# A change to a kernel

A Trainium2 kernel in Tile. Each change is traced through the code before it is run; then its result is given, and at the end why.

## The inputs

From the reference program:

~~~python
D_MODEL = 2048
BATCH = 1
SEQ = 256
DEPTH = 1
D_MIX = D_MODEL
HEAD_DIM = 64
NSA_HEADS = 16
NSA_KV_GROUPS = 2
NSA_REP = NSA_HEADS // NSA_KV_GROUPS
NSA_WIDTH = NSA_HEADS * HEAD_DIM
KV_WIDTH = NSA_KV_GROUPS * HEAD_DIM
CMP_BLOCK = 32
CMP_STRIDE = 16
CMP_HIDDEN = 256
SEL_BLOCK = 64
SEL_TOPK = 16
WINDOW = 512
Q_BLOCK = 128
FORCED_SCORE = 1.0e4
SSM_WIDTH = D_MIX - NSA_WIDTH
SSM_HEADDIM = 64
SSM_HEADS = SSM_WIDTH // SSM_HEADDIM
SSM_GROUPS = 4
SSM_REP = SSM_HEADS // SSM_GROUPS
SSM_STATE = 128
CONV_WIDTH = 4
CHUNK = 256
XBC_WIDTH = SSM_WIDTH + 2 * SSM_GROUPS * SSM_STATE
ROPE_THETA = 500000.0
ROT_DIM = HEAD_DIM // 4
N_EXPERT_GROUPS = 4
EXPERTS_PER_GROUP = 8
N_EXPERTS = N_EXPERT_GROUPS * EXPERTS_PER_GROUP
EXPERT_TOPK = 2
D_EXPERT = 512
MOE_BLOCK = 128
DEEPNORM_ALPHA = (2 * DEPTH) ** 0.25
DEEPNORM_BETA = (8 * DEPTH) ** -0.25
NORM_EPS = 1e-5
PROJ_WIDTHS = (NSA_WIDTH, 6 * KV_WIDTH, 3 * NSA_HEADS, SSM_WIDTH, XBC_WIDTH, SSM_HEADS)
~~~

## The kernel

This version passes the check below. Parts that the changes do not touch are left out, as marked.

~~~python
import math
from contextlib import ExitStack
import numpy as np
import concourse.bass as bass
import concourse.tile as tile
from concourse import mybir
from concourse._compat import with_exitstack
F32 = mybir.dt.float32
F32R = mybir.dt.float32r
BF16 = mybir.dt.bfloat16
I32 = mybir.dt.int32
AF = mybir.ActivationFunctionType
OP = mybir.AluOpType
X = mybir.AxisListType.X
PSUM = bass.MemoryType.PSUM
P = 128
T = 256
D = 2048
KT = D // P
NEG = -1.0e30
ALPHA = 2.0 ** 0.25
EPS = 1e-5
TINY = float(np.finfo(np.float32).tiny)
INV_FREQ = (np.float32(500000.0) ** (-np.arange(0, 16, 2, dtype=np.float32) / np.float32(16))).astype(np.float32)
# ... lines 25 to 27 left out
MAGIC = 12582912.0
NE = 32
CAP = 64
FE = 512
NBLK = 7
RAW = ("A", "B")
SPLIT = ("C", "D", "E")
XT_HI, XT_LO = (10, 11), "ACC"
QS, DXU = "F", "F"
KS = 16
YN, QHL = "G", ("G", 20)
XBC = (19, 20)
XTOK = (19, 20)
EARLY, CMP = 16, 19
CW1 = ("F", "G")
KHL = 20
ZS = 16
YS_HI, YS_LO = 10, 11
HP = (10, 11)
RT = 19
XGS = 19
RING = ((20, 16), "F", "H", "I", "G", "A", "B", "E", "C", "D", "ACC")
WORK = 23
CHUNKS = ["a", "kv", "q0", "q1", "x0", "x1", "x2", "x3", "z0", "z1"]
COLUMNS = [("conv_w", 64), ("conv_b", 16), ("ssm_norm_w", 8), ("cmp_k_b1", 2), ("cmp_v_b1", 2),
           ("cmp_k_pe", 16), ("cmp_v_pe", 16), ("ln1_g", 16), ("ln1_b", 16)]
def bcast_rows(ap, n=P):
    return bass.AP(tensor=ap.tensor, offset=ap.offset, ap=[[0, n]] + [list(d) for d in ap.ap])
@with_exitstack
def block_kernel(ctx: ExitStack, tc: tile.TileContext, I: dict, out: bass.AP):
    nc = tc.nc
    pe, dve, act, pool = nc.tensor, nc.vector, nc.scalar, nc.gpsimd
    consts = ctx.enter_context(tc.tile_pool(name="consts", bufs=1))
    big = ctx.enter_context(tc.tile_pool(name="big", bufs=1))
    ps = ctx.enter_context(tc.tile_pool(name="ps", bufs=1, space=PSUM))
    ctx.enter_context(tc.manual_schedule())
    BANKS = {"acc": 3, "s": 2, "t": 2, "o": 1}
    def bank(tag, name, dt=F32):
        return ps.tile([P, 512], dt, name=name, tag=tag, bufs=BANKS[tag])
    extra = {}
    def slot(i, name, dt=F32):
        if isinstance(i, str):
            return (extra[0] if i in "HI" else big).tile([P, 4096], dt, name=name, tag=f"d{i}")
        return (extra[0] if i > 20 else big).tile([P, 2048], dt, name=name, tag=f"s{i}")
    def halves(t):
        return [t[:, :2048], t[:, 2048:]]
    def f(ap):
        return ap.bitcast(F32)
    x_raw = [slot(XTOK[h], f"xraw{h}") for h in range(2)]
    def load_x(c):
        nc.sync.dma_start(x_raw[c // 2][:, 1024 * (c % 2):1024 * (c % 2) + 1024], I["x_t"][c])
    early = slot(EARLY, "early")
    ident = consts.tile([P, P], F32, name="ident")
    dve.memset(ident, 1.0)
    pool.affine_select(ident, ident, pattern=[[1, P]], compare_op=OP.is_equal, fill=0.0, base=0,
                       channel_multiplier=-1)
    fctx = ExitStack()
    fr = fctx.enter_context(tc.tile_pool(name="front", bufs=1))
    wk = fctx.enter_context(tc.tile_pool(name="fwork", bufs=2))
    pos_i = fr.tile([P, 2], I32, name="pos_i")
    nc.scalar.dma_start(pos_i, I["positions"][0].rearrange("(a p) -> p a", p=P))
    posc_i = fr.tile([16, 1], I32, name="posc_i")
# ... lines 90 to 92 left out
    heads = fr.tile([P, 48], F32, name="heads")
    dtb, nega, dsk = [heads[:, 16 * j:16 * j + 16] for j in range(3)]
    columns = fr.tile([P, 284], F32, name="columns")
    pcol, cw2v = columns[:, :156], columns[:, 156:].rearrange("p (k c) -> p k c", k=2)
    off, at = {}, 0
# ... lines 98 to 100 left out
    def load_small():
        nc.scalar.dma_start(heads, bcast_rows(I["heads"]))
        nc.scalar.dma_start(columns, I["columns"])
    def load_small2():
        nc.sync.dma_start(ln1.rearrange("p j k -> p (j k)"), I["ln1_pk"])
    identb = fr.tile([P, P], BF16, name="identb")
    identr = fr.tile([P, P], F32R, name="identr")
    maskb = fr.tile([P, P], BF16, name="maskb")
# ... lines 109 to 116 left out
    tri = fr.tile([P, T], F32, name="tri")
# ... lines 118 to 120 left out
    cm01 = fr.tile([P, 2, 16], F32, name="cm01")
# ... lines 122 to 124 left out
    blockm = fr.tile([P, 8], F32, name="blockm")
# ... lines 126 to 142 left out
    ones = consts.tile([P, P], F32, name="ones")
    dve.memset(ones, 1.0)
    onesb = consts.tile([P, P], BF16, name="onesb")
    dve.memset(onesb, 1.0)
    strictb = consts.tile([P, P], BF16, name="strictb")
# ... lines 148 to 150 left out
    epsc = consts.tile([P, 1], F32, name="epsc")
    dve.memset(epsc, EPS)
    slots = consts.tile([P, P], F32, name="slots")
    pool.iota(slots, pattern=[[1, P]], base=1, channel_multiplier=0, allow_small_or_imprecise_dtypes=True)
    desc = consts.tile([P, NE], F32, name="desc")
    pool.iota(desc, pattern=[[-1, NE]], base=NE, channel_multiplier=0, allow_small_or_imprecise_dtypes=True)
    bi = consts.tile([P, 8], F32, name="bi")
    pool.iota(bi, pattern=[[1, 8]], base=0, channel_multiplier=0, allow_small_or_imprecise_dtypes=True)
    ln1 = consts.tile([P, 2, KT], F32, name="ln1")
    dve.tensor_copy(identb, ident)
    dve.tensor_copy(identr, ident)
    cmneg = fr.tile([P, 2, 16], F32, name="cmneg")
    dve.tensor_scalar(cmneg, cm01, -1.0, -NEG, op0=OP.add, op1=OP.mult)
    ohr = fr.tile([64, 16], F32R, name="ohr")
# ... lines 165 to 167 left out
    NP = len(pieces)
    raws, splits = {}, {}
    def load(i):
        if i >= NP:
            return
        n, w, k4 = pieces[i]
        if i % 2 == 0:
            raws["t"] = halves(slot(RAW[i // 2 % 2], f"raw{i}"))
        t = raws["t"][i % 2][:, :4 * w]
        nc.sync.dma_start(t, I["w_a"][i] if n == "a" else I["w_dense"][i - 4])
        raws[i] = t.rearrange("p (k c) -> p k c", k=4)
    def split(i, half=None):
        if i >= NP:
            return
# ... lines 182 to 184 left out
        hi, lo = splits[i]
# ... lines 186 to 197 left out
    def split_x(c):
        raw = x_raw[c // 2].rearrange("p (k t) -> p k t", t=T)
        for j in range(2):
            k = slice(4 * (c % 2) + 2 * j, 4 * (c % 2) + 2 * j + 2)
            hi = xh[c // 2][:, k]
            act.copy(hi, raw[:, k])
            dve.tensor_tensor(xl[c // 2][:, k], raw[:, k], f(hi), op=OP.subtract)
    cw1, cw1t = [], {}
    def load_cw1(j):
        kv, h = j // 2, j % 2
        if h == 0:
            cw1.append([])
            cw1t[0] = halves(slot(CW1[kv], "cw1"))
        t = cw1t[0][h]
        nc.sync.dma_start(t, I["cmp_w1"][j])
        cw1[kv].append(t.rearrange("p (k c) -> p k c", c=256))
    cs = fr.tile([P, 2, 2, 8], F32, name="cs")
    csc = fr.tile([16, 1, 2, 8], F32, name="csc")
    def rope_table(tab, pos, n, cols, name):
        pf = fr.tile([n, cols, 1], F32, name=name + "_pf")
        dve.tensor_copy(pf[:, :, 0], pos)
        ang = wk.tile([n, cols, 2, 8], F32, name=name + "_ang", tag="qrt")
        for j in range(8):
            dve.tensor_scalar(ang[:, :, :, j], pf.to_broadcast([n, cols, 2]), float(INV_FREQ[j]), None, op0=OP.mult)
        k = wk.tile([n, cols, 2, 8], F32, name=name + "_k", tag="qrs")
# ... lines 223 to 233 left out
    def rope(dst, src, cos, sin, tmp):
        x1, x2 = src[..., 0:8], src[..., 8:16]
        dve.tensor_mul(tmp[..., 0:8], x2, sin)
        dve.tensor_mul(tmp[..., 8:16], x1, sin)
        dve.tensor_mul(dst[..., 0:8], x1, cos)
        dve.tensor_mul(dst[..., 8:16], x2, cos)
        dve.tensor_sub(dst[..., 0:8], dst[..., 0:8], tmp[..., 0:8])
        dve.tensor_add(dst[..., 8:16], dst[..., 8:16], tmp[..., 8:16])
    pacc = {}
    yh, yl = {}, {}
    def xk(tl, kt):
        return tl[kt // 8][:, kt % 8]
    def mm(i):
        n, w, k4 = pieces[i]
        hi, lo = splits.pop(i)
# ... lines 249 to 290 left out
    def half_done(i, n, last):
        split(i + 2, 1)
        if last and i < NP - 1:
            evac(n, 0, pacc[n][0])
        for fn, args in mid.get(i, []):
            fn(*args)
    cmp_ = {}
    gates = fr.tile([P, 2, 16, 3], F32, name="gates")
    dt = fr.tile([P, 2, 16], F32, name="dt")
    v_sb = fr.tile([P, 2, 2, P], F32, name="v_sb")
# ... lines 301 to 303 left out
    acc = {}
    stats = consts.tile([P, 2, 8, 6], F32, name="stats")
    def conv(q4, b, p):
        cw0, cb0 = off["conv_w"], off["conv_b"]
        col = lambda r, ct: pcol[:, r + ct:r + ct + 1]
        cts = [4 * q4 + 2 * b + j for j in range(2)]
        src = [p[:, j * T:(j + 1) * T] for j in range(2)]
        dst = [xbc[q4 // 2][:, ct % 8] for ct in cts]
        for j in range(2):
            act.activation(dst[j], src[j], AF.Identity, scale=col(cw0 + 48, cts[j]), bias=col(cb0, cts[j]))
        for s in (1, 2, 3):
            for j in range(2):
                dve.scalar_tensor_tensor(dst[j][:, s:], src[j][:, :T - s], col(cw0 + 16 * (3 - s), cts[j]),
                                         dst[j][:, s:], op0=OP.mult, op1=OP.add)
    def evac_q(n, a, pq):
        p = pq.rearrange("p (h d) -> p h d", d=64)
        if a == 0:
            qhl[n] = slot(QHL[int(n[1])], "qhl", F32R)[:, :2048].rearrange("p (a h u d) -> p a h u d", a=2, h=8, u=2)
        qr = wk.tile([P, 8, 64], F32, name="qr", tag="w2")
        act.activation(qr, p, AF.Copy, scale=0.125)
        tmp = wk.tile([P, 8, 16], F32, name="qrt")
        src = wk.tile([P, 8, 16], F32, name="qrs")
        dve.tensor_scalar(src, p[:, :, 0:16], 0.125, None, op0=OP.mult)
        rope(qr, src, cs[:, a, 0:1, :].to_broadcast([P, 8, 8]), cs[:, a, 1:2, :].to_broadcast([P, 8, 8]), tmp)
        qrs[n, a] = qr
    def split_q(n, a):
        qr, qh = qrs.pop((n, a)), qhl[n][:, a]
        act.copy(qh[:, :, 0], qr)
        dve.tensor_tensor(qh[:, :, 1], qr, f(qh[:, :, 0]), op=OP.subtract)
    def evac(n, a, pb):
# ... lines 334 to 340 left out
        elif n == "kv":
# ... lines 342 to 345 left out
            kr = wk.tile([P, 2, 2, 64], F32, name="kr", tag="w2")
            act.copy(kr, pk)
            dve.tensor_copy(v_sb[:, a], p[:, :, 1, :])
            tmp = wk.tile([P, 2, 2, 16], F32, name="krt", tag="qrt")
# ... lines 350 to 368 left out
        else:
# ... lines 370 to 373 left out
            else:
                dve.tensor_add(acc[a][:, s], acc[a][:, s], pb)
                for h in range(2):
                    dve.bn_stats(stats[:, a, 2 * c + h], acc[a][:, 512 * c + 256 * h:512 * c + 256 * h + 256])
    def final_sums(cut, a, p):
        h = cut.start // 256
        v = acc[a][:, 1536 + cut.start:1536 + cut.stop]
        dve.tensor_add(v, v, p)
        if h == 1 and a == 0:
            for b in range(2):
                sums_t(3, b, (0, 1))
        dve.bn_stats(stats[:, a, 6 + h], v)
    dta = fr.tile([P, 2, 16], F32, name="dta")
    nacs = fr.tile([P, 2, 16], F32, name="nacs")
    acr = fr.tile([64, T], F32R, name="acr")
    def gates_dt():
        gf = gates.rearrange("p a h c -> p (a h c)")
        act.activation(gf, gf, AF.Exp, scale=-1.0)
        dve.tensor_scalar(gf, gf, 1.0, None, op0=OP.add)
        dve.reciprocal(gf, gf)
        dneg = fr.tile([P, 2, 16], F32, name="dneg")
# ... lines 395 to 404 left out
    def decay_sums():
# ... lines 406 to 414 left out
        zero = wk.tile([64, T], F32, name="zero", tag="w1")
# ... lines 416 to 420 left out
    kcr = fr.tile([P, 2, 2, 16], F32R, name="kcr")
# ... lines 422 to 439 left out
    def cmp_hidden():
        ph = bank("t", "p_hid")[:, :256]
        for i in range(8):
            for kv in range(2):
                for j in range(2):
                    q = 32 * (2 * kv + j)
                    pe.matmul(ph[q:q + 32], kb[kv][:, 2 * i + j].rearrange("p g c -> p (g c)"),
                              cw1[kv][i // 4][:, (2 * i + j) % 8], start=(i == 0), stop=(i == 7),
                              skip_group_check=True)
        hs = wk.tile([P, 256], F32, name="hs", tag="w1")
        act.copy(hs, ph)
        cmp_[1] = hs
    def cmp_gelu():
# ... lines 453 to 457 left out
        for kv in range(2):
            b0 = off["cmp_k_b1" if kv == 0 else "cmp_v_b1"]
            ht = fr.tile([P, 2, 2, 16], F32, name=f"hidT{kv}")
# ... lines 461 to 465 left out
    def cmp_keys():
# ... lines 467 to 473 left out
        tmpc = fr.tile([16, 2, 16], F32, name="kct")
# ... lines 475 to 478 left out
    def cmp_keys_t():
        kc2 = cmp_[2]
        pkt = bank("t", "p_kct")[:, :32].rearrange("p (g c) -> p g c", g=2)
        for g in range(2):
            pe.transpose(pkt[:, g], kc2[:, g].rearrange("p u d -> p (u d)"), ident[:16, :16])
        dve.tensor_copy(kcr[:, :, 0], pkt)
        dve.tensor_tensor(kcr[:, :, 1], pkt, f(kcr[:, :, 0]), op=OP.subtract)
    vcb, pcT = {}, {}
    def cmp_values_rep(g):
        vcb["rep"] = wk.tile([P, 2, 8, 16], F32, name="rep", tag="w1")
        dve.tensor_copy(vcb["rep"], hidT[1][:, :, g, None, :].to_broadcast([P, 2, 8, 16]))
    def cmp_values(g):
        rep = vcb.pop("rep")
        vcb[g] = fr.tile([P, 8, 64], F32, name=f"vcb{g}")
        pvc = bank("t", "p_vc")[:, :64]
        for m in range(2):
            pe.matmul(pvc, rep[:, m].rearrange("p r c -> p (r c)"), cw2v[:, m], start=(m == 0), stop=(m == 1))
        dve.tensor_tensor(vcb[g], pvc[:, None, :].to_broadcast([P, 8, 64]),
                          blockm[:, :, None].to_broadcast([P, 8, 64]), op=OP.mult)
    ks_ = {}
    qs = {}
    def keys_t(a):
        if a == 0:
            ks_[0] = slot(KS, "kst", F32R).rearrange("p (h y g t) -> p h y g t", h=2, y=2, g=2)
        for h in range(2):
            pt = bank("t", "p_kt", F32R)
            for j in range(4):
                pe.transpose(pt[:, j * P:(j + 1) * P], khl[0][:, a, h, j].rearrange("p u d -> p (u d)"), identr)
            (act.copy if h else dve.tensor_copy)(
                ks_[0][:, h, :, :, a * P:(a + 1) * P], f(pt).rearrange("p (y g t) -> p y g t", y=2, g=2))
    def queries_t(half, a):
        if a == 0 and half == 0:
            for i, t in enumerate(halves(slot(QS, "qs", F32R))):
                qs[i] = t.rearrange("p (h t) -> p h t", t=T)
        for j in range(2):
            pt = bank("t", "p_qt", F32R)
            for h in range(4):
                pe.transpose(pt[:, h * P:(h + 1) * P], qhl[f"q{half}"][:, a, 4 * j + h].rearrange("p u d -> p (u d)"),
                             identr)
            (act.copy if j else dve.tensor_copy)(
                qs[half][:, 4 * j:4 * j + 4, a * P:(a + 1) * P], f(pt).rearrange("p (h t) -> p h t", h=4))
    def cmp_scores(g):
        for a in range(2):
            psc = bank("t", "p_sc")[:, :256].rearrange("p (h u c) -> p h u c", h=8, u=2)
            for h in range(8):
                pe.matmul(psc[:, h], qs[g][:, h, a * P:(a + 1) * P], kcr[:, g].rearrange("p u c -> p (u c)"),
                          start=True, stop=True)
            sc = wk.tile([P, 8, 16], F32, name="sc")
            dve.tensor_tensor(sc, psc[:, :, 0], cmneg[:, a, None, :].to_broadcast([P, 8, 16]), op=OP.add)
            dve.tensor_tensor(sc, sc, psc[:, :, 1], op=OP.add)
            scs[g, a] = sc
    def cmp_softmax(g, a):
        sc = scs[g, a]
        mx = wk.tile([P, 8], F32, name="scm")
# ... lines 533 to 536 left out
        sm = wk.tile([P, 8], F32, name="scs")
# ... lines 538 to 543 left out
    def cmp_probs_t(g):
        pt = bank("t", "p_pct")
        for a in range(2):
            pe.transpose(pt[:, a * P:(a + 1) * P], scs[g, a].rearrange("p h c -> p (h c)"), ident)
        pcT[g] = fr.tile([P, T], F32, name="pcT")
        act.copy(pcT[g], pt[:, :T])
    PR, PT = {}, {}
    def scores(h):
        g, hh = h // 8, h % 8
        pr = wk.tile([P, 2, 2, T], F32, name="pr")
        nm = wk.tile([P, 2, 2], F32, name="nm")
        sm = wk.tile([P, 2, 2], F32, name="sm")
# ... lines 556 to 573 left out
    def probs_t(h):
        pr = PR.pop(h)
        PT[h] = wk.tile([P, 2, 384], F32, name="pT")
        for y in range(2):
            pt = bank("t", "p_pt")[:, :384]
            pe.transpose(pt[:, 0:P], pr[:, 0, y, 0:P], ident)
            pe.transpose(pt[:, P:2 * P], pr[:, 1, y, 0:P], ident)
            pe.transpose(pt[:, 2 * P:3 * P], pr[:, 1, y, P:2 * P], ident)
            (act.copy if y else dve.tensor_copy)(PT[h][:, y], pt)
# ... lines 583 to 599 left out
    def xbc_silu(h):
        v = xbc[h].rearrange("p c t -> p (c t)")
        act.activation(v, v, AF.Silu)
    def xs_t(j, a):
        if j == 0 and a == 0:
            dxs, u2 = halves(slot(DXU, "dxu"))
            ssm["dxs"] = dxs.rearrange("p (a h d) -> p a h d", a=2, d=64)
            ssm["u2"] = u2.rearrange("p (c t) -> p c t", t=T)
        pt = bank("t", "p_xs")
        for i in range(4):
            pe.transpose(pt[:, i * P:(i + 1) * P], xbc[0][:, 4 * j + i, a * P:(a + 1) * P], ident)
        dve.tensor_tensor(ssm["dxs"][:, a, 8 * j:8 * j + 8], pt.rearrange("p (h d) -> p h d", d=64),
                          dt[:, a, 8 * j:8 * j + 8, None].to_broadcast([P, 8, 64]), op=OP.mult)
    def decays(i):
        g = i // 2
        if i % 2 == 0:
# ... lines 616 to 618 left out
            cbm = wk.tile([P, 384], F32, name="cbm", tag="pT")
# ... lines 620 to 626 left out
        dc = wk.tile([P, 2, 384], F32, name="dc", tag="pr")
# ... lines 628 to 637 left out
        py = bank("o", "p_y")[:, :T]
# ... lines 639 to 648 left out
    def z_silu(h):
        z = zs_[0][:, 4 * h:4 * h + 4].rearrange("p c t -> p (c t)")
        act.activation(z, z, AF.Silu)
    def gate_z(g):
        u = ssm["u2"][:, 2 * g:2 * g + 2]
        dve.tensor_mul(u, u, zs_[0][:, 2 * g:2 * g + 2])
    def norm_squares(g):
        u2 = ssm["u2"]
        if g == 0:
            yh["1"] = slot(YS_HI, "ys_hi", F32R).rearrange("p (c t) -> p c t", t=T)
            yl["1"] = slot(YS_LO, "ys_lo", F32R).rearrange("p (c t) -> p c t", t=T)
        ssm["sq", g] = wk.tile([P, 2, T], F32, name="sq", tag="w2")
        act.activation(ssm["sq", g], u2[:, 2 * g:2 * g + 2], AF.Square)
    def norm_var(g):
        sq = ssm.pop(("sq", g))
        pv = bank("t", "p_var")[:, :T]
        for n in range(2):
            pe.matmul(pv, ones, sq[:, n], start=(n == 0), stop=(n == 1))
        rs = wk.tile([P, T], F32, name="rs", tag="w1")
        act.activation(rs, pv, AF.Sqrt, scale=1.0 / 256.0, bias=epsc)
        ssm["rs", g] = rs
    def group_norm(g):
        u2 = ssm["u2"]
        rs = ssm.pop(("rs", g))
        dve.reciprocal(rs, rs)
        nw0 = off["ssm_norm_w"]
        for i in (2 * g, 2 * g + 1):
            dve.scalar_tensor_tensor(u2[:, i], u2[:, i], pcol[:, nw0 + i:nw0 + i + 1], rs, op0=OP.mult, op1=OP.mult)
    def norm_split(g):
        s = slice(2 * g, 2 * g + 2)
        act.copy(yh["1"][:, s], ssm["u2"][:, s])
        dve.tensor_tensor(yl["1"][:, s], ssm["u2"][:, s], f(yh["1"][:, s]), op=OP.subtract)
    def reload_x():
        for a, t in enumerate(halves(slot("ACC", "acc"))):
            acc[a] = t
            nc.sync.dma_start(acc[a], I["x"][a * P:(a + 1) * P])
    rt = {}
    def load_router():
        t = slot(RT, "rt")
        rt["w"] = t[:, :576].rearrange("p (k c) -> p k c", c=36)
        rt["lts"] = t[:, 1744:2000]
        rt["at"] = [t[:, 576 + 512 * j:1088 + 512 * j].rearrange("p (k t) -> p k t", k=4) for j in range(2)]
        rt["bw"] = t[:, 1976:2048].rearrange("p (v c) -> p v c", v=2)
        rt["cw"] = t[:, 1672:1744].rearrange("p (v c) -> p v c", v=2)
        rt["b"] = t[:, 1600:1636]
        rt["sel"] = t[:, 1636:1672]
        nc.sync.dma_start(t[:, :576], I["w_router"])
        nc.sync.dma_start(rt["b"], bcast_rows(I["b_router"]))
    def router_weights():
        tmp = wk.tile([P, KT, 36], F32, name="rtt", tag="pr")
        dve.tensor_add(rt["sel"], ident[:, 0:36], ident[:, 64:100])
        pool.tensor_tensor(tmp, rt["w"], pcol[:, 140:156, None].to_broadcast([P, KT, 36]), op=OP.mult)
        dve.tensor_reduce(rt["bw"][:, 1], tmp.rearrange("p k c -> p c k"), axis=X, op=OP.add)
        pool.tensor_tensor(rt["w"], rt["w"], pcol[:, 124:140, None].to_broadcast([P, KT, 36]), op=OP.mult)
        dve.tensor_reduce(rt["bw"][:, 0], rt["w"].rearrange("p k c -> p c k"), axis=X, op=OP.add)
    def router_sums():
        pw = bank("t", "p_rw")[:, :72]
        pe.matmul(pw, ones, rt["bw"].rearrange("p v c -> p (v c)"), start=True, stop=True)
        dve.tensor_scalar(rt["cw"][:, 0], pw[:, :36], -1.0, None, op0=OP.mult)
        dve.tensor_tensor(rt["cw"][:, 1], pw[:, 36:], rt["b"], op=OP.add)
    def sums_t(c, a, ks=(0, 1, 2, 3)):
        pt = bank("t", "p_at")
        for k in ks:
            pe.transpose(pt[:, k * P:(k + 1) * P], acc[a][:, c * 512 + k * P:c * 512 + (k + 1) * P], ident)
        s = slice(ks[0], ks[-1] + 1)
        act.copy(rt["at"][a][:, s], pt.rearrange("p (k t) -> p k t", k=4)[:, s])
    def router(c, a, ks):
        for k in ks:
            pe.matmul(rt["lg"][:, a], rt["at"][a][:, k], rt["w"][:, 4 * c + k], start=False, stop=(k == 3),
                      skip_group_check=True)
    def router_t(c):
        if c == 0:
            rt["lt"] = bank("s", "p_lt")[:, :T]
        for k2, a, u in [(k2, a, u) for k2 in (0, 2) for a in range(2) for u in range(2)]:
            k = k2 + u
            pe.matmul(rt["lt"][64 * u:64 * u + 36, a * P:(a + 1) * P], rt["w"][:, 4 * c + k], rt["at"][a][:, k],
                      start=(c == 0 and k < 2 and a == 0), stop=(c == 2 and k > 1), skip_group_check=True)
    def router_back():
        lt = rt["lts"]
        dve.memset(lt, 0.0)
        for u in range(2):
            r = slice(64 * u, 64 * u + 36)
            (act.copy if u else dve.tensor_copy)(lt[r], rt["lt"][r])
    def router_sum():
        rt["lg"] = bank("s", "p_lg")[:, :72].rearrange("p (a c) -> p a c", a=2)
        for a in range(2):
            pe.matmul(rt["lg"][:, a], rt["lts"][:, a * P:(a + 1) * P], rt["sel"], start=(a == 0), stop=False,
                      skip_group_check=True)
    fill, mid = {}, {}
    def at_mid(i, fn, *args):
        mid.setdefault(i, []).append((fn, args))
    def at_piece(i, fn, *args):
        fill.setdefault(i, []).append((fn, args))
# ... lines 742 to 809 left out
    at_mid(55, router_sum)
    wgate, wup, wdown, wdown_last = I["w_gate"], I["w_up"], I["w_down"], I["w_down_last"]
    LASTP = NE // 2 - 1
    DOWN = [(512 * c, 512) for c in range(4)]
    DOWN_LAST = DOWN[:3] + [(1536, 256), (1792, 256)]
    GU = [(k, 4) for k in range(0, KT, 4)]
    def gu_pieces(nm, pr):
        return GU[:3] + [(12, 2), (14, 2)] if (nm, pr) == ("u", LASTP) else GU
    items = []
    for pr in range(NE // 2):
        gu = [(nm, src, pr, q) for nm, src in (("g", wgate), ("u", wup)) for q in gu_pieces(nm, pr)]
        dn = [("d", wdown, pr, q) for q in (DOWN_LAST if pr == LASTP else DOWN)]
        early_dn = len(RING) - 8
        if pr == LASTP:
            items.append(("row", None, pr, None))
        items += gu[:7] + dn[:early_dn] + gu[7:] + dn[early_dn:] if pr == 0 else gu + dn
    ring = {"next": 0, "tiles": {}, "free": list(RING)}
    def half_of(i):
        nm, _, _, q = items[i]
        return {2: q[0] // 2 % 2, 256: q[0] // 256 % 2}.get(q[1]) if nm != "row" else None
    def place(at, name):
        return [slot(j, name) for j in at] if isinstance(at, tuple) else [slot(at, name)]
    def ring_load(n=1):
        for i in range(ring["next"], min(ring["next"] + n, len(items))):
            nm, src, pr, q = items[i]
            half = half_of(i)
            if half == 1:
                at, ts = ring["open"]
            else:
# ... lines 839 to 841 left out
            ring["next"] = i + 1
            if nm == "row":
                t = ts[0]
                for at2, n2 in ((0, 3), (32, 2)):
                    nc.sync.dma_start(t[at2:at2 + n2, :2048], I["ln2_rows"][:n2])
                ring["tiles"][nm, pr, q] = ts, at
                continue
            if half is not None:
                t = ts[half] if len(ts) == 2 else halves(ts[0])[half]
                if nm == "d":
                    nc.sync.dma_start(t, wdown_last[half])
                else:
                    nc.sync.dma_start(t.rearrange("p (u x) -> p u x", u=2), src[pr, 3].rearrange(
                        "p (u x) -> p u x", u=2)[:, :, 2 * FE * half:2 * FE * half + 2 * FE])
                ts2 = [t[:, :1024], t[:, 1024:]]
            else:
                full = src[pr, q[0] // 512 if nm == "d" else q[0] // 4]
                if len(ts) == 2:
                    for u in range(2):
                        nc.sync.dma_start(ts[u], full[:, 2048 * u:2048 * u + 2048])
                    ts2 = ts
                else:
                    nc.sync.dma_start(ts[0], full)
                    ts2 = halves(ts[0])
            ring["tiles"][nm, pr, q] = [t.rearrange("p (f d) -> p f d", f=4) if nm == "d" else
                                        t.rearrange("p (k f) -> p k f", f=FE) for t in ts2], at
    def ring_take(*key):
        ts, at = ring["tiles"].pop(key)
        if at != "ACC" and not any(o == at for _, o in ring["tiles"].values()):
            ring["free"].append(at)
        return ts
    def ring_fill():
        while ring["next"] < len(items) and (ring["free"] or half_of(ring["next"]) == 1):
            ring_load()
# ... lines 876 to 880 left out
    for i in range(NP):
# ... lines 882 to 887 left out
        if i == 48:
            fctx.close()
            extra[0] = ctx.enter_context(tc.tile_pool(name="extra", bufs=1))
            mo = ctx.enter_context(tc.tile_pool(name="moe", bufs=1))
            mw = ctx.enter_context(tc.tile_pool(name="mwork", bufs=1))
            gb1 = mo.tile([8, 512], F32, name="gb1", tag="gb1")
            nc.sync.dma_start(gb1, I["ln1_rows"])
            descf = mo.tile([P, NE], F32, name="descf")
# ... lines 896 to 899 left out
    def norm_stats(st, name):
        mv = mo.tile([P, 2, 2], F32, name="mv" + name)
        for a in range(2):
            dve.bn_aggr(mv[:, a], st[:, a])
        rstd = mo.tile([P, 2], F32, name="rstd" + name)
        act.activation(rstd, mv[:, :, 1], AF.Sqrt, bias=epsc)
        dve.reciprocal(rstd, rstd)
        nmr = mo.tile([P, 2], F32, name="nmr" + name)
        return mv[:, :, 0], rstd, nmr
    lg = mo.tile([P, 2, 36], F32, name="lg")
# ... lines 910 to 914 left out
    alid = mo.tile([8, 8], F32, name="alid")
# ... lines 916 to 929 left out
    RES = {}
    def res_rows(j, tag="acc"):
        RES[j] = bank(tag, "p_row")
        pe.matmul(RES[j], alid[:, j:j + 1].to_broadcast([8, P]), gb1, start=True, stop=True)
    FIRST = (0, 1)
    for j in FIRST:
        res_rows(j)
    def residual(j, a):
        c = j % 4
        v = acc[a][:, 512 * c:512 * c + 512]
        if j < 4:
            t = v if c in FIRST else bank("acc", "p_rt")
            dve.tensor_tensor(t.rearrange("p (q k) -> p q k", k=KT), hv[a][:, 32 * c:32 * c + 32],
                              RES[j].rearrange("p (q k) -> p q k", k=KT), op=OP.mult)
            if c not in FIRST:
                dve.tensor_add(v, v, t)
        else:
            dve.tensor_tensor(v, v, RES[j], op=OP.add)
    def small_t(name, shape, dt_=F32):
        return mo.tile([P] + list(shape), dt_, name=name)
# ... lines 950 to 981 left out
    R = small_t("R", [2, NE])
    dve.scalar_tensor_tensor(R, prk[:, 0:2], 1.0, Mb, op0=OP.add, op1=OP.mult)
    SEL, SW = {}, {}
    def one_hots(pr):
        S = mw.tile([P, 2, P], F32, name="S", bufs=2)
        dve.tensor_tensor(S.rearrange("p a (u s) -> p a u s", u=2), slots[:, None, None, :CAP].to_broadcast([P, 2, 2, CAP]),
                          R[:, :, 2 * pr:2 * pr + 2, None].to_broadcast([P, 2, 2, CAP]), op=OP.is_equal)
        SEL[pr] = S
    def gather(dst, S, c, tags=("t",)):
        pgs = [bank(t, "p_g") for t in tags]
        at = lambda k: pgs[k * len(tags) // 4][:, k * P:(k + 1) * P]
        for k in range(4):
            for a in range(2):
                pe.matmul(at(k), hpm[a][:, 4 * c + k], S[:, a], start=(a == 0), stop=(a == 1))
        for k in range(4):
            kk = 4 * c + k
            if c % 2:
                act.activation(dst[:, kk], at(k), AF.Identity, scale=ln1[:, 0, kk:kk + 1], bias=ln1[:, 1, kk:kk + 1])
            else:
                dve.tensor_scalar(dst[:, kk], at(k), ln1[:, 0, kk:kk + 1], ln1[:, 1, kk:kk + 1], op0=OP.mult, op1=OP.add)
    def weights_t(pr):
        S = SEL.pop(pr)
# ... lines 1004 to 1009 left out
        swT = mw.tile([P, T], F32R, name="swT")
        wsl = mw.tile([P, 1], F32, name="wsl")
        act.copy(swT, pt[:, :T])
        for u in range(2):
            act.copy(wsl[64 * u:64 * u + 64], pt[64 * u:64 * u + 64, T + u:T + u + 1])
        SW[pr] = swT, wsl
    def weighted(py, wsl, i):
        w = py.shape[-1]
        hi, lo = [WK[0][:, 512 * j:512 * j + w] for j in (i % 2, 2 + i % 2)]
        act.activation(hi, py, AF.Copy, scale=wsl)
        dve.scalar_tensor_tensor(lo, py, wsl, f(hi), op0=OP.mult, op1=OP.subtract)
        return hi, lo
    def combine(swT, ys, lo, w, fin=None, init=False):
        s = slice(lo, lo + w)
        for a in range(2):
            pc = bank("acc", "p_co")[:, :w]
            for y, part in enumerate(ys):
                pe.matmul(pc, swT[:, a * P:(a + 1) * P], part, start=(y == 0), stop=(y == 1))
            if init:
                dve.tensor_copy(acc[a][:, s], pc)
            else:
                dve.tensor_add(acc[a][:, s], acc[a][:, s], pc)
            if fin:
                for h in range(lo, lo + w, 512 if lo < 1536 else 256):
                    stats2_of(a, h, acc[a][:, h:h + (512 if lo < 1536 else 256)])
                dve.tensor_mul(vg[a][:, s], acc[a][:, s], gb["g"][:, s])
    def stats2_of(a, lo, v):
        dve.bn_stats(st2[:, a, lo // 512 if lo < 1792 else 4], v)
    def sums_first(lo, w):
        pcs = [bank("acc", "p_co")[:, :w] for _ in range(2)]
        for a in range(2):
            pe.matmul(pcs[a], ident, acc[a][:, lo:lo + w], start=True, stop=False)
        return pcs
    def combine_last(pcs, swT, ys, lo, w):
        for y, part in enumerate(ys):
            for a in range(2):
                pe.matmul(pcs[a], swT[:, a * P:(a + 1) * P], part, start=False, stop=(y == 1))
        for a in range(2):
            stats2_of(a, lo, pcs[a])
            act.copy(acc[a][:, lo:lo + w], pcs[a])
    def hidden(pg, pu, xg, early=None):
        am, aT = xg[:, 8:12], xg[:, 12:16]
        parts = 2 if early is not None else 1
        n = 4 // parts
        sg = am.rearrange("p k s -> p (k s)")
        if early is None:
            act.activation(sg, pg, AF.Silu)
        else:
            sg = early
        for i in range(parts):
            s = slice(i * n, i * n + n)
            c = slice(i * n * P, (i + 1) * n * P)
            dve.tensor_mul(am[:, s].rearrange("p k s -> p (k s)"), sg[:, c], pu[:, c])
        yield
        for i in range(parts):
            pt = bank("acc" if i else "o", "p_ht")
            s = slice(i * n, i * n + n)
            for q in range(i * n, i * n + n):
                pe.transpose(pt[:, q * P:(q + 1) * P], am[:, q], ident)
            act.copy(aT[:, s], pt.rearrange("p (q s) -> p q s", q=4)[:, s])
        yield aT
    WK = {}
# ... lines 1072 to 1095 left out
    def block_table():
# ... lines 1097 to 1128 left out
        dve.tensor_scalar(base, base, float(P), float(CAP), op0=OP.mult, op1=OP.add)
    gb = {}
    vg = {}
    mv2 = mo.tile([P, 2, 2], F32, name="mv2")
    rstd2 = mo.tile([P, 2], F32, name="rstd2")
    nmr2 = mo.tile([P, 2], F32, name="nmr2")
    nhi = mo.tile([P, 2], F32R, name="nhi")
    cols = mo.tile([P, 2, 34], F32, name="cols")
    def split_rows2():
        raw, gb["g"] = halves(ring["tiles"].pop(("row", LASTP, None))[0][0])
        gb["rows"], t = halves(slot(ring["free"].pop(0), "gb2", F32R))
        gb["rowl"], gb["both"] = t[:, :T], t[:, T:T + P]
        dve.memset(f(gb["rows"])[:34], 0.0)
        act.copy(gb["rows"][0:3], raw[0:3])
        act.copy(gb["rows"][32:34], raw[32:34])
        dve.memset(cols, 0.0)
        for r in (1, 33):
            dve.memset(cols[:, :, r:r + 1], 1.0)
        dve.memset(f(gb["both"])[:34], 0.0)
        for r in (0, 32):
            dve.memset(f(gb["both"])[r:r + 1], 1.0)
        dve.tensor_tensor(gb["rows"][32:34], raw[32:34], f(gb["rows"])[32:34], op=OP.subtract)
    def rows2(j):
        p = bank("acc", "p_row")
        s = slice(512 * j, 512 * j + 512)
        pe.matmul(p, gb["both"][:34], gb["rows"][:34, s], start=True, stop=True)
        act.copy(gb["g"][:, s], p)
    def stats2(between=None):
        for a in range(2):
            dve.bn_aggr(mv2[:, a], st2[:, a])
        act.activation(rstd2, mv2[:, :, 1], AF.Sqrt, bias=epsc)
        dve.reciprocal(rstd2, rstd2)
        dve.scalar_tensor_tensor(nmr2, mv2[:, :, 0], -1.0, rstd2, op0=OP.mult, op1=OP.mult)
        dve.tensor_copy(nhi, nmr2)
        dve.tensor_copy(cols[:, :, 0], f(nhi))
        dve.tensor_copy(cols[:, :, 32], f(nhi))
        dve.tensor_sub(cols[:, :, 2], nmr2, f(nhi))
        p = bank("t", "p_rl")[:, :T]
        for a in range(2):
            pe.matmul(p[:34, a * P:(a + 1) * P], cols[:, a], ident, start=True, stop=True)
        act.copy(gb["rowl"][:34], p[:34])
        if between:
            between()
    def count_blocks():
        gb["n"] = nc.values_load(tabi[0:1, 8:9], min_val=0, max_val=NBLK)
    st2 = mo.tile([P, 2, 5, 6], F32, name="st2")
    one_hots(0)
    dve.tensor_copy(cnt, prk[:, 2])
    xg = slot(XGS, "xg").rearrange("p (k s) -> p k s", s=P)
    gather(xg, SEL[0], 0, ("t", "o"))
    ring_fill()
    besides = {(0, "g", 0): [(gather, xg, SEL[0], 1), (gather, xg, SEL[0], 2)], (0, "g", 1): [(gather, xg, SEL[0], 3)],
               (0, "u", 0): [(weights,)],
               (1, "u", 0): [(block_table,)], (8, "u", 2): [(count_blocks,)],
               (LASTP, "u", 0): [(split_rows2,)]}
    for pr in range(NE // 2):
        besides.setdefault((pr, "u", 1), []).append((weights_t, pr))
    for j in range(2, 8):
        besides[j, "g", 0] = [(res_rows, j)]
        besides[j, "g", 1] = [(residual, j, 0)]
        besides[j, "g", 2] = [(residual, j, 1)]
    for j in range(4):
        besides.setdefault((LASTP, "u", (2, 2.5)[j // 2]), []).append((rows2, j))
    for pr in range(NE // 2):
        pg, pu = bank("s", "p_gate"), bank("s", "p_up")
# ... lines 1194 to 1212 left out
        xg = slot(XGS, "xg").rearrange("p (k s) -> p k s", s=P)
# ... lines 1214 to 1220 left out
        if pr < LASTP:
            gather(xg, SEL[pr + 1], 1)
        if pr == 0:
            acc[0], acc[1] = halves(slot("ACC", "sum"))
            for j in FIRST:
                for a in range(2):
                    residual(j, a)
        late = None
        for i, (lo, w) in enumerate(DOWN_LAST if pr == LASTP else DOWN):
            tl = ring_take("d", pr, (lo, w))
            py = bank("t" if pr == LASTP or i in (1, 2) else "acc", "p_dn")[:, :w]
            for q in range(4):
                for u in range(2):
                    pe.matmul(py[64 * u:64 * u + 64, :], aT[:, q, 64 * u:64 * u + 64], tl[u][:, q], start=(q == 0),
                              stop=(q == 3), skip_group_check=True)
            ring_fill()
            ys = weighted(py, SW[pr][1], i)
            if late:
                combine(*late)
            if pr < LASTP and i in (0, 3):
                gather(xg, SEL[pr + 1], 2 + (i == 3))
            late = (SW[pr][0], ys, lo, w, pr == LASTP, pr == 0 and i not in FIRST)
        if pr < LASTP:
            combine(*late)
        else:
            pcs = sums_first(*late[2:4])
            combine_last(pcs, *late[:4])
            s = slice(late[2], late[2] + late[3])
            def last_vg():
                for a in range(2):
                    dve.tensor_mul(vg[a][:, s], pcs[a], gb["g"][:, s])
            stats2(last_vg)
        SW.pop(pr)
    OVER = [at for at in ring["free"] if isinstance(at, str)][:4]
    ov = mw
    over = tc.If(gb["n"] > 0, preferred_fallthrough_block=False)
    with over:
        with tc.For_i(0, gb["n"], 1) as b:
            pair = nc.values_load(tabi[0:1, bass.ds(b, 1)], engines=[mybir.EngineType.SP], min_val=0, max_val=LASTP)
            member = nc.values_load(tabi[:, 9:17][0:1, bass.ds(b, 1)], engines=[mybir.EngineType.SP], min_val=0, max_val=1)
            def piece(src, i):
                return src[bass.ds(pair, 1), i].rearrange("o p (u x) -> p (o u) x", u=2)[:, bass.ds(member, 1)].rearrange(
                    "p u x -> p (u x)")
            indb = ov.tile([P, NE], F32, name="indb")
            dve.tensor_copy(indb, ind[:, bass.ds(b, 1), :].rearrange("p o e -> p (o e)"))
            baseb = ov.tile([P, 1], F32, name="baseb")
            dve.tensor_copy(baseb, base[:, bass.ds(b, 1)])
            S = ov.tile([P, 2, P], F32, name="oS", tag="S", bufs=2)
            rs = ov.tile([P, 2, 2], F32, name="ors")
            for a in range(2):
                t1 = ov.tile([P, NE], F32, name="ot1")
# ... lines 1272 to 1285 left out
            swT = ov.tile([P, T], F32R, name="oswT", tag="swT")
            wsl = ov.tile([P, 1], F32, name="owsl", tag="wsl")
# ... lines 1288 to 1291 left out
            for src, pp in ((wgate, pg), (wup, pu)):
                for q in range(4):
# ... lines 1294 to 1297 left out
                    for k in range(4):
                        kk = 4 * q + k
                        pe.matmul(pp, xg[:, kk], t[:, k], start=(kk == 0), stop=(kk == KT - 1))
            hid = hidden(pg, pu, slot(XGS, "oam").rearrange("p (k s) -> p k s", s=P))
            next(hid)
            aT = next(hid)
            for c in range(4):
                t = slot(OVER[n % 4], "w_o")[:, :2048]
                n += 1
                nc.sync.dma_start(t, piece(wdown, c))
                t = t.rearrange("p (f d) -> p f d", f=4)
                py = bank("acc", "p_dn")
                for q in range(4):
                    pe.matmul(py, aT[:, q], t[:, q], start=(q == 0), stop=(q == 3))
                ys = weighted(py, wsl, c)
                combine(swT, ys, 512 * c, 512, True)
            stats2()
    units = [(a, slice(512 * c, 512 * c + 512)) for c in range(4) for a in range(2)]
    tags = ["acc"] * 3 + ["s"] * 2 + ["t"] * 2 + ["o"]
    rows = []
    for (a, s), tag in zip(units, tags):
        rows.append(bank(tag, "p_n"))
        pe.matmul(rows[-1], gb["rowl"][:34, a * P:(a + 1) * P], gb["rows"][:34, s], start=True, stop=True)
    for (a, s), row in zip(units, rows):
        dve.scalar_tensor_tensor(acc[a][:, s], vg[a][:, s], rstd2[:, a:a + 1], row, op0=OP.mult, op1=OP.add)
        nc.sync.dma_start(out[0][a * P:(a + 1) * P, s], acc[a][:, s])
_INS = ['x', 'positions', 'w_in', 'cmp_k_pe', 'cmp_k_w1', 'cmp_k_b1', 'cmp_k_w2', 'cmp_v_pe', 'cmp_v_w1',
        'cmp_v_b1', 'cmp_v_w2', 'conv_w', 'conv_b', 'dt_bias', 'a_log', 'd_skip', 'ssm_norm_w', 'w_out', 'ln1_g',
        'ln1_b', 'w_router_group', 'b_router_group', 'w_router_expert', 'b_router_expert', 'w_gate', 'w_up',
        'w_down', 'ln2_g', 'ln2_b']
def _laid_out(inputs):
    v = {name: np.asarray(inputs[name]) for name in _INS}
    flat = lambda name: v[name].reshape(-1)
    rows = lambda m: m.reshape(-1, 4, P, m.shape[1]).transpose(0, 2, 1, 3).reshape(-1, P, 4 * m.shape[1])
    w_in, w_out, x = v["w_in"][0], v["w_out"][0], v["x"][0]
    a = {"x": x, "positions": v["positions"], "x_t": rows(np.ascontiguousarray(x.T))}
    a["w_a"] = rows(np.concatenate([w_in[:, 1024:1280], w_in[:, 1792:1840], w_in[:, 4912:4928]], axis=1))
    at = {"kv": 1280, "q0": 0, "q1": 512, "z0": 1840, "z1": 2352}
    at.update({f"x{j}": 2864 + 512 * j for j in range(4)})
    dense = [rows(w_in[:, at[n]:at[n] + 512]) for n in CHUNKS[1:]]
    dense += [rows(w_out[1024 * h:1024 * h + 1024, 512 * c:512 * c + 512]) for h in range(2) for c in range(4)]
    a["w_dense"] = np.concatenate(dense)
    k_tiles = lambda m: m.reshape(-1, P, m.shape[1]).transpose(1, 0, 2).reshape(P, -1)
    a["cmp_w1"] = np.stack([k_tiles(v[n][0][1024 * h:1024 * h + 1024]) for n in ("cmp_k_w1", "cmp_v_w1") for h in range(2)])
    a["cmp_w2"] = k_tiles(v["cmp_k_w2"][0])
    cols = np.concatenate([flat(n) for n, _ in COLUMNS]).reshape(-1, P).T
    a["columns"] = np.concatenate([cols, k_tiles(v["cmp_v_w2"][0])], axis=1)
    a["heads"] = np.concatenate([flat("dt_bias"), flat("a_log"), flat("d_skip")])
    a["w_router"] = k_tiles(np.concatenate([v["w_router_group"][0], v["w_router_expert"][0]], axis=1))
# ... lines 1347 to 1349 left out
    a["ln2_rows"] = np.stack([flat("ln2_g"), flat("ln2_b"), flat("ln2_g")])
    pairs = lambda m: m.reshape(-1, 2, *m.shape[1:]).transpose(0, 2, 3, 1, 4).reshape(len(m) // 2, m.shape[1], P, -1)
    for name in ("w_gate", "w_up"):
        a[name] = pairs(v[name][0].reshape(NE, P, 4, 4 * FE).transpose(0, 2, 1, 3))
    down = v["w_down"][0].reshape(NE, 4, P, D).transpose(0, 2, 1, 3)
    cut = lambda m, n: m.reshape(len(m), P, 4, n, D // n).transpose(0, 3, 1, 2, 4).reshape(len(m), n, P, -1)
    a["w_down"], a["w_down_last"] = pairs(cut(down, 4)), pairs(cut(down[-2:], 8))[0, 6:]
    return {name: np.ascontiguousarray(m) for name, m in a.items()}
def kernel(**inputs):
    import concourse.bacc as bacc
    from concourse.bass_utils import run_bass_kernel_spmd
    nc = bacc.Bacc("TRN2", target_bir_lowering=False, num_devices=1, dynamic_dma_scratch_size=1024)
    arrays, aps = {}, {}
    for name, a in _laid_out(inputs).items():
        arrays["in_" + name] = a
        aps[name] = nc.dram_tensor("in_" + name, a.shape, mybir.dt.from_np(a.dtype), kind="ExternalInput").ap()
    out = nc.dram_tensor("out", (1, T, D), F32, kind="ExternalOutput").ap()
    with tile.TileContext(nc) as tc:
        block_kernel(tc, aps, out)
    r = run_bass_kernel_spmd(nc, [arrays], core_ids=[0])
    return r.results[0]["out"]
~~~

## The check

Each version is built for the chip and then run in the instruction-level simulator with its race detector on. The run must end, and the outputs must be finite and agree with the reference within bounds. A version can fail by a data race, a semaphore race, a deadlock, NaN or inf, wrong values, a read of memory that it has not written, or a refusal by the build. The simulator fills memory that was never written with NaN and refuses most reads of bytes that still belong to an earlier tile. Tile gives a tile its slot at its first write; tiles of one tag take their slots in the order in which the code first writes them, while other ready work may be reordered; a deadlock over slots is found when the kernel is built. The race detector takes semaphore waits and drains, with what follows from them, as order. Queue order serves between TensorE's matmuls and transposes, except in the row-tile case below; on another engine it does not order a compute instruction's write after an earlier compute instruction's read, whatever the distance. It also counts as data races, when nothing orders them, two engines on one PSUM bank and 32-partition quadrant, reads included; two matmuls from different row tiles of one tiling mode into one bank and quadrant; and two Pool instructions in which different Q7 cores both read or both write the same 16 partitions, the cores being counted from each operand's start partition. A wait on an engine's compute instruction covers its earlier compute instructions. Most reads of SBUF or PSUM bytes last written under another tensor's name are refused, padding included.

## Change 1, to the kernel above

~~~diff
--- before.py
+++ after.py
@@ -1,5 +1,6 @@
 import math
 from contextlib import ExitStack
+from functools import partial
 import numpy as np
 import concourse.bass as bass
 import concourse.tile as tile
@@ -811,7 +812,7 @@
     wgate, wup, wdown, wdown_last = I["w_gate"], I["w_up"], I["w_down"], I["w_down_last"]
     LASTP = NE // 2 - 1
     DOWN = [(512 * c, 512) for c in range(4)]
-    DOWN_LAST = DOWN[:3] + [(1536, 256), (1792, 256)]
+    DOWN_LAST = DOWN[:2] + [(c, 256) for c in range(1024, D, 256)]
     GU = [(k, 4) for k in range(0, KT, 4)]
     def gu_pieces(nm, pr):
         return GU[:3] + [(12, 2), (14, 2)] if (nm, pr) == ("u", LASTP) else GU
@@ -849,7 +850,7 @@
             if half is not None:
                 t = ts[half] if len(ts) == 2 else halves(ts[0])[half]
                 if nm == "d":
-                    nc.sync.dma_start(t, wdown_last[half])
+                    nc.sync.dma_start(t, wdown_last[(q[0] - 1024) // 256])
                 else:
                     nc.sync.dma_start(t.rearrange("p (u x) -> p u x", u=2), src[pr, 3].rearrange(
                         "p (u x) -> p u x", u=2)[:, :, 2 * FE * half:2 * FE * half + 2 * FE])
@@ -1030,23 +1031,34 @@
             else:
                 dve.tensor_add(acc[a][:, s], acc[a][:, s], pc)
             if fin:
-                for h in range(lo, lo + w, 512 if lo < 1536 else 256):
-                    stats2_of(a, h, acc[a][:, h:h + (512 if lo < 1536 else 256)])
+                n = 512 if lo < 1024 else 256
+                for h in range(lo, lo + w, n):
+                    stats2_of(a, h, acc[a][:, h:h + n])
                 dve.tensor_mul(vg[a][:, s], acc[a][:, s], gb["g"][:, s])
     def stats2_of(a, lo, v):
-        dve.bn_stats(st2[:, a, lo // 512 if lo < 1792 else 4], v)
-    def sums_first(lo, w):
-        pcs = [bank("acc", "p_co")[:, :w] for _ in range(2)]
-        for a in range(2):
-            pe.matmul(pcs[a], ident, acc[a][:, lo:lo + w], start=True, stop=False)
-        return pcs
-    def combine_last(pcs, swT, ys, lo, w):
+        dve.bn_stats(st2[:, a, lo // 512 if lo < 1024 else lo // 256 - 2], v)
+    CO = {}
+    def sums_first(c):
+        CO[c] = [bank(t, "p_cs") for t in {1: ("s", "s"), 2: ("acc", "acc"), 3: ("acc", "o")}[c]]
+        for a in range(2):
+            pe.matmul(CO[c][a], ident, acc[a][:, 512 * c:512 * c + 512], start=True, stop=False,
+                      skip_group_check=True)
+    def combine_last(swT, ys, lo, w, scale=True):
+        ps_ = [t[:, lo % 512:lo % 512 + w] for t in CO[lo // 512]]
         for y, part in enumerate(ys):
             for a in range(2):
-                pe.matmul(pcs[a], swT[:, a * P:(a + 1) * P], part, start=False, stop=(y == 1))
-        for a in range(2):
-            stats2_of(a, lo, pcs[a])
-            act.copy(acc[a][:, lo:lo + w], pcs[a])
+                pe.matmul(ps_[a], swT[:, a * P:(a + 1) * P], part, start=False, stop=(y == 1), skip_group_check=True)
+        for a in range(2):
+            stats2_of(a, lo, ps_[a])
+        if scale:
+            scale_last(lo, w)
+    def scale_last(lo, w):
+        for a in range(2):
+            dve.tensor_mul(vg[a][:, lo:lo + w], CO[lo // 512][a][:, lo % 512:lo % 512 + w], gb["g"][:, lo:lo + w])
+    def sums_back():
+        for c in CO:
+            for a in range(2):
+                act.copy(acc[a][:, 512 * c:512 * c + 512], CO[c][a])
     def hidden(pg, pu, xg, early=None):
         am, aT = xg[:, 8:12], xg[:, 12:16]
         parts = 2 if early is not None else 1
@@ -1132,7 +1144,6 @@
     mv2 = mo.tile([P, 2, 2], F32, name="mv2")
     rstd2 = mo.tile([P, 2], F32, name="rstd2")
     nmr2 = mo.tile([P, 2], F32, name="nmr2")
-    nhi = mo.tile([P, 2], F32R, name="nhi")
     cols = mo.tile([P, 2, 34], F32, name="cols")
     def split_rows2():
         raw, gb["g"] = halves(ring["tiles"].pop(("row", LASTP, None))[0][0])
@@ -1158,11 +1169,11 @@
             dve.bn_aggr(mv2[:, a], st2[:, a])
         act.activation(rstd2, mv2[:, :, 1], AF.Sqrt, bias=epsc)
         dve.reciprocal(rstd2, rstd2)
+        both = lambda t: t[:, :, None].to_broadcast([P, 2, 2])
+        dve.scalar_tensor_tensor(cols[:, :, 0:33:32].bitcast(F32R), both(mv2[:, :, 0]), -1.0, both(rstd2), op0=OP.mult,
+                                 op1=OP.mult)
         dve.scalar_tensor_tensor(nmr2, mv2[:, :, 0], -1.0, rstd2, op0=OP.mult, op1=OP.mult)
-        dve.tensor_copy(nhi, nmr2)
-        dve.tensor_copy(cols[:, :, 0], f(nhi))
-        dve.tensor_copy(cols[:, :, 32], f(nhi))
-        dve.tensor_sub(cols[:, :, 2], nmr2, f(nhi))
+        dve.tensor_sub(cols[:, :, 2], nmr2, cols[:, :, 0])
         p = bank("t", "p_rl")[:, :T]
         for a in range(2):
             pe.matmul(p[:34, a * P:(a + 1) * P], cols[:, a], ident, start=True, stop=True)
@@ -1171,7 +1182,7 @@
             between()
     def count_blocks():
         gb["n"] = nc.values_load(tabi[0:1, 8:9], min_val=0, max_val=NBLK)
-    st2 = mo.tile([P, 2, 5, 6], F32, name="st2")
+    st2 = mo.tile([P, 2, 6, 6], F32, name="st2")
     one_hots(0)
     dve.tensor_copy(cnt, prk[:, 2])
     xg = slot(XGS, "xg").rearrange("p (k s) -> p k s", s=P)
@@ -1236,25 +1247,34 @@
             ring_fill()
             ys = weighted(py, SW[pr][1], i)
             if late:
-                combine(*late)
-            if pr < LASTP and i in (0, 3):
-                gather(xg, SEL[pr + 1], 2 + (i == 3))
-            late = (SW[pr][0], ys, lo, w, pr == LASTP, pr == 0 and i not in FIRST)
-        if pr < LASTP:
-            combine(*late)
-        else:
-            pcs = sums_first(*late[2:4])
-            combine_last(pcs, *late[:4])
-            s = slice(late[2], late[2] + late[3])
-            def last_vg():
-                for a in range(2):
-                    dve.tensor_mul(vg[a][:, s], pcs[a], gb["g"][:, s])
-            stats2(last_vg)
+                late()
+            if pr < LASTP:
+                if i in (0, 3):
+                    gather(xg, SEL[pr + 1], 2 + (i == 3))
+            elif i < 3:
+                sums_first(i + 1)
+            if pr < LASTP or i == 0:
+                late = partial(combine, SW[pr][0], ys, lo, w, pr == LASTP, pr == 0 and i not in FIRST)
+            else:
+                late = partial(combine_last, SW[pr][0], ys, lo, w, lo < 1536)
+        late()
+        if pr == LASTP:
+            stats2(partial(scale_last, 1536, 512))
         SW.pop(pr)
     OVER = [at for at in ring["free"] if isinstance(at, str)][:4]
     ov = mw
-    over = tc.If(gb["n"] > 0, preferred_fallthrough_block=False)
-    with over:
+    def second_norm():
+        units = [(a, slice(512 * c, 512 * c + 512)) for c in range(4) for a in range(2)]
+        tags = ["t"] * 2 + ["s"] * 2 + ["acc"] * 3 + ["o"]
+        rows = []
+        for (a, s), tag in zip(units, tags):
+            rows.append(bank(tag, "p_n"))
+            pe.matmul(rows[-1], gb["rowl"][:34, a * P:(a + 1) * P], gb["rows"][:34, s], start=True, stop=True)
+        for (a, s), row in zip(units, rows):
+            dve.scalar_tensor_tensor(vg[a][:, s], vg[a][:, s], rstd2[:, a:a + 1], row, op0=OP.mult, op1=OP.add)
+            nc.sync.dma_start(out[0][a * P:(a + 1) * P, s], vg[a][:, s])
+    with tc.If(gb["n"] > 0, preferred_fallthrough_block=False) as arms:
+        sums_back()
         with tc.For_i(0, gb["n"], 1) as b:
             pair = nc.values_load(tabi[0:1, bass.ds(b, 1)], engines=[mybir.EngineType.SP], min_val=0, max_val=LASTP)
             member = nc.values_load(tabi[:, 9:17][0:1, bass.ds(b, 1)], engines=[mybir.EngineType.SP], min_val=0, max_val=1)
@@ -1312,15 +1332,9 @@
                 ys = weighted(py, wsl, c)
                 combine(swT, ys, 512 * c, 512, True)
             stats2()
-    units = [(a, slice(512 * c, 512 * c + 512)) for c in range(4) for a in range(2)]
-    tags = ["acc"] * 3 + ["s"] * 2 + ["t"] * 2 + ["o"]
-    rows = []
-    for (a, s), tag in zip(units, tags):
-        rows.append(bank(tag, "p_n"))
-        pe.matmul(rows[-1], gb["rowl"][:34, a * P:(a + 1) * P], gb["rows"][:34, s], start=True, stop=True)
-    for (a, s), row in zip(units, rows):
-        dve.scalar_tensor_tensor(acc[a][:, s], vg[a][:, s], rstd2[:, a:a + 1], row, op0=OP.mult, op1=OP.add)
-        nc.sync.dma_start(out[0][a * P:(a + 1) * P, s], acc[a][:, s])
+            second_norm()
+    with arms.Else():
+        second_norm()
 _INS = ['x', 'positions', 'w_in', 'cmp_k_pe', 'cmp_k_w1', 'cmp_k_b1', 'cmp_k_w2', 'cmp_v_pe', 'cmp_v_w1',
         'cmp_v_b1', 'cmp_v_w2', 'conv_w', 'conv_b', 'dt_bias', 'a_log', 'd_skip', 'ssm_norm_w', 'w_out', 'ln1_g',
         'ln1_b', 'w_router_group', 'b_router_group', 'w_router_expert', 'b_router_expert', 'w_gate', 'w_up',
@@ -1353,7 +1367,7 @@
         a[name] = pairs(v[name][0].reshape(NE, P, 4, 4 * FE).transpose(0, 2, 1, 3))
     down = v["w_down"][0].reshape(NE, 4, P, D).transpose(0, 2, 1, 3)
     cut = lambda m, n: m.reshape(len(m), P, 4, n, D // n).transpose(0, 3, 1, 2, 4).reshape(len(m), n, P, -1)
-    a["w_down"], a["w_down_last"] = pairs(cut(down, 4)), pairs(cut(down[-2:], 8))[0, 6:]
+    a["w_down"], a["w_down_last"] = pairs(cut(down, 4)), pairs(cut(down[-2:], 8))[0, 4:]
     return {name: np.ascontiguousarray(m) for name, m in a.items()}
 def kernel(**inputs):
     import concourse.bacc as bacc
~~~

### Trace

1. Hunks in the diff's order.
- The `partial` import.
- `DOWN_LAST` becomes (0,512), (512,512), (1024,256), (1280,256), (1536,256), (1792,256).
- `wdown_last` is indexed by `(q[0] - 1024) // 256`.
- `combine` and `stats2_of` get new statistics indices.
- `sums_first(c)` and `combine_last` use `CO`: tags s,s / acc,acc / acc,o. `scale_last` and `sums_back` are new.
- `nhi` is removed, and `cols` is written through a strided F32R view.
- `st2` grows to 6 entries.
- The down loop uses `late()`, and `stats2` takes a partial.
- `second_norm` is now a function with another tag order. It writes `vg`, and is called in the `For_i` body and in `Else`.
- The host slice becomes `[0, 4:]`.

2. Do the host array and ring agree? `cut(down[-2:], 8)` gives 8 pieces of 4*256 = 1024 columns per expert, and `pairs` gives [1,8,128,2048]. `[0, 4:]` keeps pieces starting at 1024, 1280, 1536, 1792. The indices are (1024-1024)//256 = 0, then 1, 2, 3. Each destination is 2048 wide, either `ts[half]` or a half of 4096. They agree.

3. Does `half_of` pair the pieces properly? 1024//256%2 = 0, 1280 gives 1, 1536 gives 0, 1792 gives 1. Each half 1 directly follows its half 0, and `ring_fill` goes on when `half_of(ring["next"]) == 1`, so both halves are loaded before either is taken. `ring_take` keeps the place while the other half remains. Slots for the last pair's down weights: 1+1+1+1 = 4, as before with 3+1. The lines of `ring_load` that set `ring["open"]` are left out; the printed use of `ring["open"]` fits two successive openings.

4. Statistics indices. lo 0 gives 0, 512 gives 1, 1024 gives 4-2 = 2, 1280 gives 3, 1536 gives 4, 1792 gives 5. `st2` holds six, all written before `bn_aggr`. In the overflow loop `combine(..., 512 * c, 512, True)` splits c=2 into 1024 and 1280, c=3 into 1536 and 1792, so the same six are rewritten. Unequal counts (512 and 256) already occurred in the five-entry form.

5. The last pair's loop by hand.
- i=0: p_dn in t; `late` is None; `sums_first(1)` takes s,s; late = combine for 0.
- i=1: `combine` takes acc twice, and its results are consumed by DVE; `sums_first(2)` takes two acc; late = combine_last(512, scale True).
- i=2: combine_last uses `CO[1]`, whole banks; `sums_first(3)` takes acc and o; late = 1024.
- i=3: 1024 goes to `CO[2]` columns 0:256; late = 1280.
- i=4: 1280 goes to columns 256:512; late = 1536, scale False.
- i=5: 1536 goes to `CO[3]`; late = 1792, which runs after the loop.
Then `stats2` scales 1536:2048. Every column 512..2047 gets both its statistics and its scale once.

6. Can a bank be demanded while its holder still needs it? The s banks held `pg` and `pu`, whose readers finish in `hidden` before aT. Acc: `combine`'s A and B end with its `dve.tensor_add`. `CO[2]` takes C and A, `CO[3]` takes B; that is three, and no later acc request precedes the last scale. The o bank served `p_ht`, copied by `act.copy(aT...)` earlier. p_dn alternates over two t banks, and `p_rl` takes a t whose p_dn reader `weighted` is already issued. No cycle here.

7. Are the accumulations right? `sums_first` writes 512 columns on all four quadrants with start=True, setting all bits. Later matmuls have start=False, into whole banks or halves, so they add; as the Trainium skill's PSUM page states, a matmul without first_mm adds where the bit is set. No second start touches these banks, since each tile owns its bank. The seed goes through the PE with `ident`, which is the safe form. A split group with `skip_group_check=True` raises no group complaint.

8. Is the seed `acc[a][:, 512c:...]` final? It was last written by the previous pair's `combine`, issued before this pair, and the residuals end at j=7. The combine at i=1 touches only 0:512, which no seed reads.

9. Bank conflict inside `CO[2]`: DVE reads half 0 (stats, scale) while PE may write half 1. This is one tile in one bank, and Tile serialises two engines on one bank of a tensor. ACT in `sums_back` against DVE reads is covered in the same way.

10. Operands. `scale_last` reads one PSUM input and `gb["g"]` from SBUF; bn_stats reads PSUM 512 wide. `gb["g"]` is complete from `rows2` at "u" 2 and 2.5. All are legal for VectorE.

11. The `cols` rewrite. `0:33:32` names 0 and 32, so the output is [128,2,2]; inputs `mv2[:, :, 0]` and `rstd2` broadcast to the same shape. Both hold -mean*rstd rounded to F32R; the bitcast keeps 4-byte elements. `nmr2` is the unrounded product, and column 2 = nmr2 - column 0 is the low part. Columns 1 and 33 keep 1.0 from `split_rows2`. Values equal the former `nhi` route. No reader of `nhi` remains in the printed lines, and `cols` keeps its name, so written bytes and reads agree.

12. Buffer reuse in `weighted`: i=5 writes in quarters 1 and 3, last read by the piece i=3, whose `late()` was issued at i=4. The dependency is on one tile, so it is tracked.

13. `second_norm` sits at the indent of `stats2()`, inside `For_i`. Does a second trip spoil values? Trip 1 adds to `acc` and sets `vg = acc*g` for all four c, then normalises `vg` in place and stores it. Trip 2: `combine` adds to `acc`, which second_norm no longer overwrites, and rewrites all `vg` before use. The last trip stores the full result. The former form wrote `acc`; here that would have been wrong, but the destination is `vg`. Stores of trip 1 against `vg` writes of trip 2 are separated by the back edge's drain and all-engine barrier.

14. Overflow path entry: `sums_back` copies `CO[1..3]` into `acc` columns 512..2047; columns 0..511 were already updated by `combine`. It runs once, before the loop. With n > 0 at least one trip occurs, so a store happens; with n = 0 `Else` stores.

15. `Else` path: who wrote `vg`? Columns 0:512 by combine's fin, the rest by `scale_last`. Rows reuse all eight banks: t held `p_rl`, copied to `rowl`; s held `CO[1]`; acc held `CO[2]` and `CO[3]`; o held `CO[3]`. Their last reader in text is `sums_back` in the other arm. Could `Else` wait on an ACT read that never ran there? Tile generates the waits and documents Else directly after If, as here; nothing printed shows a defect. This remains builder behaviour and cannot be convicted from the lines.

16. `OVER` takes string places from the free list; the taking order of places is unchanged. `vg`'s allocation is left out; the old final norm also read it after the loop, so it stays apart from `OVER`. It is stored by a sync DMA to an F32 output, which needs it to be F32; that line is unseen, though its role as a plain product supports it.

17. Ordinary pairs: the `partial(combine, ...)` argument order matches swT, ys, lo, w, fin, init. The gathers at i 0 and 3 still come after the late combine. For the last pair fin is True only at i=0 and init is False.

18. Weighing: no fault follows from the printed lines. The riskiest new access is the reuse of CO banks by `second_norm` in `Else`, after reads before the If and in the other arm; it is closed by Tile's tracking and by `scale_last` being issued before the If. Next come the step slice with bitcast and the unseen `vg` dtype. The forecast is a pass.

Verdict before the run: it passes the check (chance of passing: 77 in 100).

### Result

The version deadlocked.

~~~text
DeadlockException: Deadlock detected!
Tile p_sw_8342 (needed by I-8237, BassTileLoopBlock from kernel.py::1278) is waiting for a slot of tag 'o' of pool 'ps' (bufs=1); all of that tag's slots are held by p_cs_8153.
If the tiles on a line above must be live at the same time, raise bufs= for their tag or give some of them another tag.
  line 1381, in kernel: with tile.TileContext(nc) as tc:
~~~

## Trying a fix

The message says that p_sw_8342, needed by I-8237, the loop block from line 1278, waits for tag 'o' of pool 'ps', bufs=1, held by p_cs_8153. That is `CO[3][1]`: `sums_first(3)` takes acc and o. The tile is taken outside the If, yet its last readers are the copies of `sums_back()`, which the change put inside the arm. Likely its release belongs to the outer level and follows the whole If, while the loop inside the If needs the bank. Step 6 stopped at the last scale. The same read pins all of `CO`: two s banks, three acc and o, against the loop's p_dn and p_co in acc. So every outer PSUM tile must see its last use before the If. Moving the one call mends all six; retagging o would leave acc held.

~~~diff
--- before.py
+++ after.py
@@ -1274,6 +1274,6 @@
             dve.scalar_tensor_tensor(vg[a][:, s], vg[a][:, s], rstd2[:, a:a + 1], row, op0=OP.mult, op1=OP.add)
             nc.sync.dma_start(out[0][a * P:(a + 1) * P, s], vg[a][:, s])
+    sums_back()
     with tc.If(gb["n"] > 0, preferred_fallthrough_block=False) as arms:
-        sums_back()
         with tc.For_i(0, gb["n"], 1) as b:
             pair = nc.values_load(tabi[0:1, bass.ds(b, 1)], engines=[mybir.EngineType.SP], min_val=0, max_val=LASTP)
~~~

All six `CO` banks are then read for the last time at the level that took them, so they can be released before either arm asks for a bank. The copies follow the final scales and fill `acc` columns 512 to 2047 once, which both arms tolerate. No space is added. What remains is what the build had not yet reached: slots in `Else`, `vg` used in both arms, and the strided `cols` write. These look sound, so a pass is likely. Chance of passing: 82 in 100.

The patched version passed the check.

The pass confirms that reading every `CO` bank for the last time before the If ends the slot deadlock. It does not settle where the build puts a release, which the try marked as likely, and the patched version was not run on a chip. The try's sentence that every outer PSUM tile must see its last use before the If is too strict: that holds where the block wants the tile's tag and the slots left free do not suffice. The patch cures the fault. It gives up the copies' place on the overflow path alone: they now run with no overflow block too, before `Else` takes the banks.

## Why change 1 failed

The rule that decides the case comes from Tile's treatment of an If as one discrete unit: a tile taken outside it needs its last reader in front of it where the block wants a slot of the same tag and no other slot of that tag is free, as with `o` and its one slot. The run bears that out, since moving the one call was enough. Whether the release falls after the whole If or the block asks for its slots on entry is not shown by the message; the same repair serves for both.

Before the change, `combine_last` copied with `act.copy(acc[a][:, lo:lo + w], pcs[a])`, and `last_vg` read `pcs` inside `stats2`, both in front of the If. No printed line in the arm read a PSUM tile taken outside it.

On a chip. The build stops while the instructions are being ordered, so no program exists and nothing reaches a chip.

The trace in hindsight. The forecast was wrong. Step 6 counted banks only up to `p_rl` and closed with "No cycle here", leaving out the banks that `CO` carries into the If. Step 14 visited the place, said of `sums_back` that it "runs once, before the loop", and checked only values. Step 15 saw that the last reader of the `CO` banks in text is `sums_back` in an arm, but asked about an ACT wait in `Else`, not about the slot. Step 18 said that no fault follows from the printed lines, which is false, and rested on Tile's tracking, which orders accesses and does not promise a free slot.

The printed code showed the risk: `"o": 1`, `3: ("acc", "o")`, and the loop body's `hidden(pg, pu, ...)`, which takes `bank("acc" if i else "o", "p_ht")`, so the loop needs tag `o` whatever its left-out lines do.

Step 10 also set "512 wide" for the `bn_stats` reads: only the chunk at 512 is that wide; the later ones are 256.

To carry over. When a change carries a tile into a Tile If that needs new tiles of the same tag, count the slots held at the block's entry. If those left free do not suffice, enough of the holders must have their last readers before the block, or their tag must get more `bufs=`, or some of the tiles another tag.
